# A change to a kernel

A Trainium2 kernel in Tile. Each change is traced through the code before it is run; then its result is given, and at the end why.

## The inputs

From the reference program:

~~~python
D_MODEL = 1024
BATCH = 1
SEQ = 256
DEPTH = 2
FOX_HEADS = 8
FOX_HEAD_DIM = 64
FOX_WIDTH = FOX_HEADS * FOX_HEAD_DIM
MLA_HEADS = 8
MLA_NOPE_DIM = 64
MLA_ROPE_DIM = 32
MLA_V_DIM = 64
MLA_WIDTH = MLA_HEADS * MLA_V_DIM
D_MIX = FOX_WIDTH + MLA_WIDTH
Q_LORA_RANK = 256
KV_LORA_RANK = 128
ROPE_THETA = 10000.0
IN_WIDTH = 3 * FOX_WIDTH + FOX_HEADS + Q_LORA_RANK + KV_LORA_RANK + MLA_ROPE_DIM
Q_BLOCK = 128
N_GROUPS = 8
EXPERTS_PER_GROUP = 4
N_EXPERTS = N_GROUPS * EXPERTS_PER_GROUP
TOP_K_IN_GROUP = 2
D_EXPERT = 256
EXPERT_BLOCK = 128
NORM_EPS = 1e-6
MIX_WIDTH = D_MODEL // 2
RET_HEAD_DIM = 128
RET_HEADS = MIX_WIDTH // RET_HEAD_DIM
RET_CHUNK = 128
ROPE_BASE = 10000.0
RWKV_HEAD_DIM = 64
RWKV_HEADS = MIX_WIDTH // RWKV_HEAD_DIM
DECAY_LORA = 64
AAA_LORA = 64
GATE_LORA = 128
CONV_WIDTH = 3
N_BRANCHES = 3
RET_COLS = 4 * MIX_WIDTH
RWKV_COLS = 3 * MIX_WIDTH + DECAY_LORA + AAA_LORA + GATE_LORA
CONV_COLS = 3 * MIX_WIDTH
N_GROUPS_2 = 4
TOP_K = 2
def setup_inputs(seed=0):
    out = dict(first_inputs(seed))
    for name, value in second_inputs(seed + 1).items():
        if name != "x":
            out[name + "_2"] = value
    return out
def setup_inputs(seed=0):
    import zlib
    import numpy as np
    out = dict(_drawn_inputs(seed))
    spreads = {}
    factors = {'q_norm': 2.889,
     'norm1_g_2': 3.206,
     'norm2_g_2': 3.994,
     'final_norm_g_2': 8.601,
     'b_ada_2': 2.672,
     'b_gate_2': 8.0,
     'ret_gn_g_2': 8.0,
     'rwkv_k_k_2': 17.804,
     'rwkv_gn_g_2': 29.979,
     'b_router_group_2': 22.755,
     'b_router_expert_2': 7.081}
    for name, (base, spread) in spreads.items():
        noise = np.random.default_rng([zlib.crc32(name.encode()), seed]).standard_normal(out[name].shape)
        drawn = base * np.exp(spread * noise) if base else spread * noise
        out[name] = __import__('jax').numpy.asarray(drawn.astype(out[name].dtype))
    for name, factor in factors.items():
        out[name] = (out[name] * factor).astype(out[name].dtype)
    return out
~~~

## The kernel

This version passes the check below. Parts that the changes do not touch are left out, as marked.

~~~python
import math
from contextlib import ExitStack, contextmanager, nullcontext
import numpy as np
import concourse.bass as bass
import concourse.tile as tile
from concourse import mybir
from concourse.bass import ds
F32 = mybir.dt.float32
BF = mybir.dt.bfloat16
F32R = mybir.dt.float32r
I32 = mybir.dt.int32
AF = mybir.ActivationFunctionType
OP = mybir.AluOpType
AX = mybir.AxisListType
PSUM = bass.MemoryType.PSUM
S, D = 256, 1024
NE = 32
CAP = 32
NOV = 16
BIG = 1e30
EPS = 1e-6
RINGS = dict(a=3, c=3, b1=3, b2=3, s1=8, e=2, s2=dict(s=8, d=6, t=3))
# ... lines 23 to 33 left out
P2, NP2 = _cols([("norm1", 8), ("norm2", 8)])
# ... lines 35 to 38 left out
ROT, NROT = _cols([("inv16", 16), ("inv64", 64)])
# ... lines 40 to 55 left out
def consts2():
# ... lines 57 to 59 left out
    blk = (p[:, None] // 64 == p[None, :] // 64)
# ... lines 61 to 72 left out
    return fill(ROT, NROT, dict(inv16=f(16), inv64=f(64)))
# ... lines 74 to 97 left out
        self.block, self.used = block, 0
    def tile(self, shape, dt=F32, name=None):
        n, size = int(np.prod(shape[1:])), 2 if dt == BF else 1
        v = self.block[:shape[0], self.used:self.used + -(-n // size)]
        self.used += -(-n // size)
        if dt == BF:
            v = v.bitcast(BF)[:, :n]
        names = "abc"[:len(shape) - 1]
        return v.rearrange(f"p ({' '.join(names)}) -> p {' '.join(names)}", **dict(zip(names, shape[1:])))
class Stream:
    def __init__(self, tc, engine):
        self.tc, self.last = tc, None
        self.engine, self.seq, self.next, self.head = engine, [], 0, 0
        self.pools, self.live, self.held = {}, {}, []
    def ring(self, name, pool, cap):
        self.pools[name] = (pool, cap)
# ... lines 114 to 116 left out
    def pump(self):
        while self.next < len(self.seq):
            rings, parts = self.seq[self.next]
            ring = next((r for r in rings if r in self.pools and self.live[r] < self.pools[r][1]), None)
# ... lines 121 to 135 left out
        for _ in range(n):
# ... lines 137 to 139 left out
class Kernel:
    def __init__(self, ctx, tc, a, out):
        self.ctx, self.tc, self.nc, self.a, self.out = ctx, tc, tc.nc, a, out
        nc = self.nc
        g = self.glob = ctx.enter_context(tc.tile_pool(name="glob", bufs=1, reuse_waits="tile"))
        self.st = Stream(tc, nc.sync)
        self.offset = {}
        self.nsplit, self.wbufs = 0, 2
        self.H = g.tile([128, 2, D], F32, name="H")
# ... lines 149 to 160 left out
        self.rstd = g.tile([128, 2], F32, name="rstd2")
    def ring(self, ctx, name, cap, pump=True, side=None):
        pool = ctx.enter_context(self.tc.tile_pool(name="ring" + name, bufs=cap, reuse_waits="tile", side=side))
# ... lines 164 to 168 left out
    def hold_pool(self, ctx, name):
        self.hold = name
        ctx.callback(lambda: self.st.pools.pop(name))
        return ctx.enter_context(self.tc.tile_pool(name="hold" + name, bufs=1, reuse_waits="tile"))
# ... lines 173 to 179 left out
    def split(self, pool, src, shape, tags=("wh", "wl"), pool_every=0):
# ... lines 181 to 187 left out
        eng = nc.gpsimd if pool_every and self.nsplit % pool_every == 0 else nc.vector
# ... lines 189 to 237 left out
    def out_proj(self, pool, psum, work, mg, gate_row, part, tag="t5", bufs=4):
        for c in range(2):
            w = self.st.get().rearrange("p (k c) -> p k c", k=8)
            units = self.tok_units(pool, psum, w, 512, mg)
            for kk in range(3):
                next(units)
                if c and kk == 1:
                    part(0)
            try:
                next(units)
# ... lines 248 to 252 left out
        part(1)
# ... lines 254 to 256 left out
    def rsqrt(self, pool, out, x, n):
        self.nc.gpsimd.tensor_tensor(out, x, self.c("m05")[:, :n], op=OP.pow)
    def row_rstd(self, sb, junk):
        nc = self.nc
        ss = sb.tile([128, 2], F32, name="ss")
        self.norm_square = nc.scalar.activation(junk[0], self.H[:, 0], AF.Square, accum_out=ss[:, 0:1])
        nc.vector.scalar_tensor_tensor(junk[1], self.H[:, 1], 1.0, self.H[:, 1], op0=OP.mult, op1=OP.mult,
                                       accum_out=ss[:, 1:2])
        ms = sb.tile([128, 2], F32, name="ms")
        nc.vector.tensor_scalar(ms, ss, 1.0 / D, EPS, op0=OP.mult, op1=OP.add)
        r = sb.tile([128, 2], F32, name="rstd")
        self.rsqrt(sb, r, ms, 2)
        return r
    def route_start(self, sb, psum, tag, wr, npart, bufs=1):
        self.rt = dict(wr=wr, n=wr.shape[2], ss=sb.tile([128, npart, 2], F32, name="rss"), part=0, npart=npart,
                       lt=psum.tile([128, 2, wr.shape[2]], F32, name="lt", tag=tag, bufs=bufs))
    def route_part(self, psum, tag, bufs, xT, junk, k0, nk):
        nc, rt = self.nc, self.rt
        for t in range(2):
            nc.scalar.activation(junk[:, :128 * nk], self.H[:, t, 128 * k0:128 * (k0 + nk)], AF.Square,
                                 accum_out=rt["ss"][:, rt["part"], t:t + 1])
        rt["part"] += 1
        for kk in range(0, nk, 2):
            p = psum.tile([128, 2, 2, 128], F32, name="pT", tag=tag, bufs=bufs)
            for i in range(2):
                for t in range(2):
                    k = k0 + kk + i
                    nc.tensor.transpose(p[:, i, t], self.H[:, t, 128 * k:128 * k + 128], self.ident)
# ... lines 285 to 294 left out
    def route_end(self, sb, row):
        nc, rt = self.nc, self.rt
        ss = sb.tile([128, 2], F32, name="rms2")
        nc.vector.tensor_reduce(ss, rt["ss"].rearrange("p n t -> p t n"), axis=AX.X, op=OP.add)
        nc.vector.tensor_scalar(ss, ss, 1.0 / D, EPS, op0=OP.mult, op1=OP.add)
        self.rsqrt(sb, self.rstd, ss, 2)
        L = self.logits[:, :, :rt["n"]]
        nc.vector.tensor_tensor(L, rt["lt"], self.rstd[:, :, None].to_broadcast([128, 2, rt["n"]]), op=OP.mult)
        if row is not None:
            nc.vector.tensor_tensor(L, L, row[:, None, :].to_broadcast([128, 2, rt["n"]]), op=OP.add)
    def normed(self, sb, work, psum, flat, hold, gain, shift=None):
        nc = self.nc
        r = self.row_rstd(sb, [flat("junk"), flat("junk")])
        dg = work.tile([128, 2, 128], F32, name="dg", tag="t5", bufs=3)
# ... lines 309 to 313 left out
        for kk in range(4):
            p = psum[kk % len(psum)].tile([128, 2, 2, 128], F32, name="pT", tag="mm")
            for i in range(2):
                for t in range(2):
                    k = 2 * kk + i
                    nc.tensor.matmul(p[:, i, t], lhsT=self.H[:, t, 128 * k:128 * k + 128], rhs=dg[:, t], start=True,
                                     stop=True)
            for i in range(2):
                k = 2 * kk + i
                h, l = hi[k // 4][:, k % 4], lo[k // 4][:, k % 4]
                src, g = p[:, i].rearrange("p t s -> p (t s)"), gain[:, k:k + 1]
                if shift is None:
                    self.norm_act = nc.scalar.activation(h, src, AF.Copy, scale=g)
                    self.norm_dve = nc.vector.scalar_tensor_tensor(l, src, g, h.bitcast(F32), op0=OP.mult, op1=OP.subtract)
                else:
                    b = shift[:, k:k + 1]
                    nc.scalar.activation(h, src, AF.Identity, scale=g, bias=b)
                    f = work.tile([128, 256], F32, name="hf", tag="shm")
                    if i:
                        nc.scalar.activation(f, src, AF.Identity, scale=g, bias=b)
# ... lines 334 to 336 left out
                out.append((h, l))
        return out
    def add_moe_loads(self, blk, l, rings):
        gu, dn = self.a[f"gu{blk}_{l}"], self.a[f"dn{blk}_{l}"]
        whole = lambda t: t
        if blk == 1:
            for p in range(NE // 2):
# ... lines 344 to 350 left out
                self.st.add(rings, [(lambda t, o=o, w=w: t[:, o:o + w], dn[e, :, i * w:(i + 1) * w])
                                    for w in [2048 // cut] for a, e in enumerate((2 * p, 2 * p + 1)) for i in range(cut)
# ... lines 353 to 365 left out
        for n in widths:
            src = self.a[name][o:o + 128 * n].rearrange("(p x) -> p x", p=128)
            self.st.add(rings, [(lambda t, n=n: t[:, :n], src)])
            o += 128 * n
        self.offset[name] = o
    def add_mixer1_loads(self, l):
# ... lines 372 to 401 stand in the diff
        names = "abc"[:len(shape)]
        pat = f"p z ({' '.join(names)}) -> p z {' '.join(names)}"
        kw = dict(zip(names, shape))
        for d, u, v, op in ((dst[0], x1, x2, OP.subtract), (dst[1], x2, x1, OP.add)):
            t = pool.tile([128, 2, n], F32, name="rot", tag=tag, bufs=bufs).rearrange(pat, **kw)
            self.nc.vector.tensor_tensor(t[:, 0], u, cos, op=OP.mult)
            self.nc.vector.tensor_tensor(t[:, 1], v, sin, op=OP.mult)
            nc.vector.tensor_tensor(d, t[:, 0], t[:, 1], op=op)
    def add_mixer2_loads(self, l, rings):
        self.add_tiles(f"wm2_{l}", [n for _, _, n in mixer2_tiles()], rings)
# ... lines 412 to 419 left out
    def ada(self, sc, z, bias, mod, work, psum):
# ... lines 421 to 429 left out
        part = work.tile([128, 512], F32, name="adapart", tag="t5", bufs=3)
        nc.scalar.copy(part, pa)
        pc = psum.tile([128, 4, 12], F32, name="padac", tag="ad", bufs=1)
        for i in range(4):
            nc.tensor.matmul(pc[:, i], lhsT=part[:, 128 * i:128 * i + 128], rhs=self.c("fold"), start=True, stop=True)
        mv, bv = (x.rearrange("p (c i) -> p c i", i=4) for x in (mod, bias))
# ... lines 436 to 445 left out
    def mixer2(self, l, prm, mod, cs, nslot, hold, spare, spare_ring, late_ring, gs2, row):
        nc, tc = self.nc, self.tc
        norm1 = prm[:, P2["norm1"][0]:P2["norm1"][0] + 8]
        cos, sin = cs
        with ExitStack() as ctx:
            slots = ctx.enter_context(tc.tile_pool(name="m2s", bufs=1, reuse_waits="tile"))
            early = ExitStack()
            eslots = early.enter_context(tc.tile_pool(name="m2e", bufs=nslot["s"], reuse_waits="tile", side="right"))
            sb = ctx.enter_context(tc.tile_pool(name="m2", bufs=1, reuse_waits="tile"))
            work = ctx.enter_context(tc.tile_pool(name="m2w", bufs=2, reuse_waits="tile"))
            psum = ctx.enter_context(tc.tile_pool(name="m2p", bufs=4, space=PSUM, reuse_waits="tile"))
# ... lines 457 to 461 left out
            t5 = lambda shape, name: work.tile(shape, F32, name=name, tag="t5", bufs=3)
# ... lines 463 to 477 left out
            nc.vector.scalar_tensor_tensor(gs, mod[:, 8:16], 1.0, norm1, op0=OP.add, op1=OP.mult)
            hT = self.normed(sb, work, [psum], flat, hold, gs, mod[:, 0:8])
# ... lines 480 to 485 left out
            def shifted(dst, w, c, mc):
                p = fproj(w, c)
                m = work.tile([128, 256], F32, name="shm", tag="shm")
                nc.scalar.activation(m, p, AF.Copy, scale=pv("mu")[:, mc:mc + 1])
# ... lines 490 to 492 left out
            def head_norm(x, nh, hd, eps, tag):
# ... lines 494 to 499 left out
                nc.scalar.activation(sq, x, AF.Square)
# ... lines 501 to 504 left out
                self.rsqrt(work, r.rearrange("p t h -> p (t h)"), va.rearrange("p t h -> p (t h)"), 2 * nh)
# ... lines 506 to 746 left out
            NA, MB, X, Y = ([None] * 2 for _ in range(4))
# ... lines 748 to 781 left out
            Ws = [carve([128, 8, 64]) for _ in range(2)]
# ... lines 783 to 804 left out
            for name, src in (("Vt", v_), ("Kt", kt), ("Bt", a_)):
                dst = tokp(name)
                toks.append(dst)
# ... lines 808 to 820 left out
            Sts = [carve([128, 4, 64]) for _ in range(2)]
            R, U, sl = (carve([128, 4, 64]) for _ in range(3))
# ... lines 823 to 859 left out
            self.st.ring(spare_ring, spare, 2)
# ... lines 861 to 873 left out
            late.append(yw)
            fill(1000)
            g1 = dflat("g1")
            self.row_of(psum, g1, mod[:, 16:24])
            ms = self.split_slot(dflat, mg[0]) + self.split_slot(dflat, mg[1])
            junk = flat("junk", F32, "t")
            self.route_start(sb, psum, "y", wr, 2)
            part = lambda c: self.route_part(psum, "ch", 2, flat("rT", F32, "t"), junk, 4 * c, 4)
            self.out_proj(work, psum, work, ms, g1, part, bufs=3)
            self.route_end(sb, row)
    def mixer1(self, l, prm, cst, bf, cs, nslot, hold, early, filler):
        nc, tc = self.nc, self.tc
        pv = lambda name: prm[:, P1[name][0]:P1[name][0] + P1[name][1]]
        cos, sin = cs
        with ExitStack() as ctx:
            slots = ctx.enter_context(tc.tile_pool(name="m1s", bufs=nslot, reuse_waits="tile"))
            sb = ctx.enter_context(tc.tile_pool(name="m1", bufs=1, reuse_waits="tile"))
            work = ctx.enter_context(tc.tile_pool(name="m1w", bufs=2, reuse_waits="tile"))
# ... lines 892 to 894 left out
            att = ctx.enter_context(tc.tile_pool(name="m1r", bufs=2, space=PSUM, reuse_waits="tile"))
            first = ExitStack()
            psum = first.enter_context(tc.tile_pool(name="m1p", bufs=2, space=PSUM, reuse_waits="tile"))
            tri, ones, cmask, sel = cst
            hT = self.normed(sb, work, [psum, att], flat, hold, pv("attn_norm"))
            wA = self.st.get()[:, :8 * 424].rearrange("p (k c) -> p k c", k=8)
            A = sb.tile([128, 2, 424], F32, name="A")
# ... lines 902 to 908 stand in the diff
                for c in range(4):
                    nc.scalar.activation(dst[:, c], self.feat_proj(work, psum, w, c, hT), AF.Copy, scale=sc)
                self.st.done()
            w = self.st.get().rearrange("p (k c) -> p k c", k=8)
            for t, p in enumerate(self.tok_proj(work, psum, w, 512, hT)):
                nc.vector.tensor_copy(fv[:, t], p)
# ... lines 915 to 932 left out
            for i in range(3):
                part = d3[:, :, 8 * i:8 * i + 8]
                nc.vector.tensor_copy(part, dd)
                if i < 2:
                    nc.vector.tensor_tensor(dd, dd, part, op=OP.subtract)
# ... lines 938 to 944 left out
            ss = sb.tile([128, 2, 2], F32, name="css")
            junk = work.tile([128, 256], F32, name="junk", tag="t5", bufs=3)
            for t in range(2):
                for i, (c0, n) in enumerate(((8, 256), (264, 128))):
                    with tc.issue_after(ln.ins):
                        nc.scalar.activation(junk[:, :n], A[:, t, c0:c0 + n], AF.Square, scale=n ** -0.5,
                                             accum_out=ss[:, t, i:i + 1])
            nc.vector.tensor_scalar(ss, ss, EPS, None, op0=OP.add)
            cr = sb.tile([128, 2, 2], F32, name="cr")
            self.rsqrt(sb, cr.rearrange("p a b -> p (a b)"), ss.rearrange("p a b -> p (a b)"), 4)
            for t in range(2):
                for i, (c0, n) in enumerate(((8, 256), (264, 128))):
# ... lines 957 to 959 left out
            for i, (dst, c0, g) in enumerate(((cqT[:, 0], 8, pv("q_norm")[:, 0:1]), (cqT[:, 1], 136, pv("q_norm")[:, 1:2]),
# ... lines 961 to 965 left out
            kpe = work.tile([128, 2, 4, 32], F32, name="kpe", tag="t5", bufs=3)
            self.rotate(work, (kpe[:, :, 0, 0:16], kpe[:, :, 0, 16:32]), A[:, :, 392:408], A[:, :, 408:424], cos, sin,
                        [2, 16], "t5", 3)
# ... lines 969 to 974 left out
            def feat_major(dst, lhs, rhs, scale):
# ... lines 976 to 978 left out
                nc.scalar.activation(dst, p, AF.Copy, scale=scale)
# ... lines 980 to 991 left out
            qr = work.tile([128, 2, 8, 32], F32, name="qr", tag="t5", bufs=3)
            pq4 = pq.rearrange("p t (h d) -> p (t h) d", h=8)
            qr4 = qr.rearrange("p t h d -> p (t h) d")
            for t in range(2):
                hh = slice(8 * t, 8 * t + 8)
                bc = lambda x: x[:, t:t + 1, :].to_broadcast([128, 8, 16])
                self.rotate(work, (qr4[:, hh, :16], qr4[:, hh, 16:]), pq4[:, hh, :16], pq4[:, hh, 16:], bc(cos), bc(sin),
                            [8, 16], "t5", 3)
# ... lines 1000 to 1011 left out
            def attention(psum, V, gain, scores, scale, ready):
                hi, lo = (flat(n, F32R).rearrange("p (c s) -> p c s", c=4) for n in ("mixh", "mixl"))
                sm = work.tile([128, 2, 8], F32, name="sm")
                def finish(pr, ox):
# ... lines 1016 to 1018 left out
                    p, g = p.rearrange("p t s -> p (t s)"), gain[:, pr:pr + 1]
                    nc.scalar.activation(hi[:, pr], p, AF.Copy, scale=g)
                    nc.vector.scalar_tensor_tensor(lo[:, pr], p, g, hi[:, pr].bitcast(F32), op0=OP.mult, op1=OP.subtract)
                    ready(pr, hi[:, pr], lo[:, pr])
                for pr in range(4):
                    ps = [psum.tile([128, 384], F32, name=f"psc{i}", tag="sc") for i in range(2)]
                    P = [work.tile([128, 384], F32, name=f"P{i}") for i in range(2)]
                    nm = work.tile([128, 2, 2], F32, name="nm")
                    for t, (q, c) in enumerate(span):
# ... lines 1028 to 1032 left out
                    for i in range(2):
                        for t, (q, c) in enumerate(span):
                            nc.vector.tensor_reduce(nm[:, i, t:t + 1], ps[i][:, c], axis=AX.X, op=OP.max)
                        nc.vector.tensor_scalar(nm[:, i], nm[:, i], -scale, None, op0=OP.mult)
                        for t, (q, c) in enumerate(span):
                            nc.scalar.activation(P[i][:, c], ps[i][:, c], AF.Exp, bias=nm[:, i, t:t + 1], scale=scale,
                                                 accum_out=sm[:, t, 2 * pr + i:2 * pr + i + 1])
                    PT = []
                    for i in range(2):
# ... lines 1042 to 1044 left out
                        PT.append(work.tile([128, 3, 128], F32, name="PT"))
# ... lines 1046 to 1059 left out
                    ms = work.tile([128, 2, 2], F32, name="oms")
# ... lines 1061 to 1085 left out
            psum = ctx.enter_context(tc.tile_pool(name="m1q", bufs=2, space=PSUM, reuse_waits="tile"))
# ... lines 1087 to 1107 left out
            def ready(pr, h, l):
                if pr == 0:
                    for j, x in enumerate(mixed):
# ... lines 1111 to 1113 left out
            junk = work.tile([128, 512], F32, name="junk", tag="t5", bufs=3)
            self.route_start(sb, att, "sc", wr, 2, 2)
            for c in range(2):
                for t in range(2):
                    self.add_out(work, acc[t][c], t, c, None)
                self.route_part(att, "mm", 2, flat("rT"), junk, 4 * c, 4)
            self.route_end(sb, None)
    def routing(self, blk, sb, small, psum):
        nc = self.nc
        ng, epg = MOE[blk]["ng"], MOE[blk]["epg"]
# ... lines 1124 to 1127 left out
        def first_max(x, m, w, name):
            im = iotam[:, None, :w].to_broadcast([128, 2, w])
            nc.vector.tensor_reduce(m, x, axis=AX.X, op=OP.max)
            c = small.tile([128, 2, w], F32, name=name + "c")
            nc.vector.tensor_tensor(c, x, m[:, :, None].to_broadcast([128, 2, w]), op=OP.is_equal)
            nc.vector.tensor_tensor(c, c, im, op=OP.mult)
            i = small.tile([128, 2], F32, name=name + "i")
            nc.vector.tensor_reduce(i, c, axis=AX.X, op=OP.min)
            o = small.tile([128, 2, w], F32, name=name + "o")
            nc.vector.tensor_tensor(o, im, i[:, :, None].to_broadcast([128, 2, w]), op=OP.is_equal)
            return o
        gm = small.tile([128, 2], F32, name="gm")
        sel = first_max(gl, gm, ng, "g")
        ge = small.tile([128, 2, ng], F32, name="ge")
        nc.vector.tensor_tensor(ge, gl, gm[:, :, None].to_broadcast([128, 2, ng]), op=OP.subtract)
        nc.scalar.activation(ge, ge, AF.Exp)
        gs = small.tile([128, 2], F32, name="gs")
        nc.vector.tensor_reduce(gs, ge, axis=AX.X, op=OP.add)
        pen = small.tile([128, 2, ng], F32, name="pen")
        nc.vector.tensor_scalar(pen, sel, BIG, -BIG, op0=OP.mult, op1=OP.add)
        elm = small.tile([128, 2, ng, epg], F32, name="elm")
# ... lines 1149 to 1151 left out
        m1 = small.tile([128, 2], F32, name="m1")
        o1 = first_max(elf, m1, NE, "a")
        el2 = small.tile([128, 2, NE], F32, name="el2")
        nc.vector.scalar_tensor_tensor(el2, o1, -2.0 * BIG, elf, op0=OP.mult, op1=OP.add)
        m2 = small.tile([128, 2], F32, name="m2")
        o2 = first_max(el2, m2, NE, "b")
        A = small.tile([128, 2, NE], BF, name="A")
        nc.vector.tensor_tensor(A, o1, o2, op=OP.add)
        e2 = small.tile([128, 2], F32, name="e2")
        nc.vector.tensor_tensor(e2, m2, m1, op=OP.subtract)
        nc.scalar.activation(e2, e2, AF.Exp)
        den = small.tile([128, 2], F32, name="den")
        nc.vector.scalar_tensor_tensor(den, e2, 1.0, gs, op0=OP.add, op1=OP.mult)
        g1 = small.tile([128, 2], F32, name="g1")
        nc.vector.reciprocal(g1, den)
        g2 = small.tile([128, 2], F32, name="g2")
        nc.vector.tensor_tensor(g2, g1, e2, op=OP.mult)
        G = sb.tile([128, 2, NE], F32, name="G")
        nc.vector.tensor_tensor(o1, o1, g1[:, :, None].to_broadcast([128, 2, NE]), op=OP.mult)
        nc.vector.tensor_tensor(o2, o2, g2[:, :, None].to_broadcast([128, 2, NE]), op=OP.mult)
        nc.vector.tensor_tensor(G, o1, o2, op=OP.add)
# ... lines 1173 to 1182 left out
        cnt = small.tile([NE, 1], F32, name="cnt")
        nc.vector.tensor_copy(cnt, pc)
        nb = small.tile([NE, 8], F32, name="nb")
# ... lines 1186 to 1194 left out
        return G, posm, nblk, nblk_bf, novf
    def gather(self, psum, xg, disp, gain, shift, w):
        nc = self.nc
        for half in range(2):
            p = psum.tile([128, 4, w], F32, name="pg", tag="ga")
            for i in range(4):
                k = 4 * half + i
                for t in range(2):
                    nc.tensor.matmul(p[:, i], lhsT=self.H[:, t, 128 * k:128 * k + 128], rhs=disp[:, t],
                                     start=t == 0, stop=t == 1)
            for i in range(4):
                k = 4 * half + i
                nc.scalar.activation(xg[:, k], p[:, i], AF.Identity, scale=gain[:, k:k + 1],
                                     bias=0.0 if shift is None else shift[:, k:k + 1])
    def hidden(self, work, psum, pgu):
        nc = self.nc
        hs = work.tile([128, 128], F32, name="hs", bufs=1)
        nc.scalar.activation(hs, pgu[:, :128], AF.Silu)
        nc.vector.tensor_tensor(hs, hs, pgu[:, 128:], op=OP.mult)
        ph = psum.tile([128, 128], F32, name="ph", tag="tr")
# ... lines 1215 to 1221 stand in the diff
            ringb = self.ring(ctx, "b", nring)
            sb = ctx.enter_context(tc.tile_pool(name="moe", bufs=1, reuse_waits="tile"))
            work = ctx.enter_context(tc.tile_pool(name="moew", bufs=2, reuse_waits="tile"))
            psum = ctx.enter_context(tc.tile_pool(name="moep", bufs=1, space=PSUM, reuse_waits="tile"))
            small = Carve(work.tile([128, D], F32, name="small", tag="Y"))
            G, posm, nblk, nblk_bf, novf = self.routing(blk, sb, small, psum)
            acc = [psum.tile([128, 512], F32, name=f"acc{j}", tag=f"acc{j}") for j in range(4)]
            units = NE // 2 if blk == 1 else NE
            per = 2 if blk == 1 else 4
            state = {}
            gate_row = None
            def prepare(q):
# ... lines 1234 to 1238 left out
                nc.vector.tensor_tensor(pick, disp.rearrange("p t e s -> p t (e s)"),
                                        self.rstd[:, :, None].to_broadcast([128, 2, 4 * CAP]), op=OP.mult)
                xg = work.tile([128, 8, 128], F32, name="xg", bufs=1)
                self.gather(psum, xg, pick, gain, shift, 128)
                state[q] = [xg, disp, work.tile([128, D], F32, name="Y")]
            def weigh(q):
                gd = work.tile([128, 2, 4, CAP], F32, name="gd", bufs=1)
                nc.gpsimd.tensor_tensor(gd, state[q][1], G[:, :, 4 * q:4 * q + 4, None].to_broadcast([128, 2, 4, CAP]),
                                        op=OP.mult)
                state[q][1] = gd
            def combine(q):
# ... lines 1250 to 1253 left out
                P = work.tile([128, 2, 128], F32, name="P")
# ... lines 1255 to 1260 left out
            def project(u, gus):
# ... lines 1262 to 1264 left out
                if blk == 1:
# ... lines 1266 to 1279 left out
            def down(u, dn, pgu):
                q, i = divmod(u, per)
                Y = state[q][2]
                es = [2 * i, 2 * i + 1] if blk == 1 else [i]
                hT = self.hidden(work, psum, pgu)
                nj = 2 if blk == 1 else 4
                dv = dn.rearrange("p (a j c) -> p a j c", a=len(es), j=nj)
                pd = psum.tile([128, 2, 256], F32, name="pd", tag="pd")
                for ab, e in enumerate(es):
# ... lines 1289 to 1296 left out
                for ab, e in enumerate(es):
# ... lines 1298 to 1300 left out
            for u in range(units - 1):
                q, i = divmod(u, per)
                if u == per:
                    tables = self.overflow_tables(sb, work, psum, G, posm, nblk, nblk_bf)
                gus = [self.st.get() for _ in range(2)]
# ... lines 1306 to 1314 left out
            if gate_col is not None:
                gate_row = work.tile([128, D], F32, name="gate_row", tag="Y")
                self.row_of(psum, gate_row, gate_col, tag="ga")
            def last():
                down(units - 1, dn, project(units - 1, gus))
                combine(NE // 4 - 1)
            def fetch(b):
                return self.overflow_fetch(blk, l, sb, work, psum, ringb, tables, gain, shift, b)
# ... lines 1323 to 1328 stand in the diff
                last()
                self.overflow_block(blk, work, psum, acc, fetched, Y)
                with tc.If(nv > 1):
                    with tc.For_i(1, nv, 1) as b:
                        self.overflow_block(blk, work, psum, acc, fetch(b), Y)
            with over.Else():
                last()
            self.st.last = None
            self.st.done(3)
            spare = [work.tile([128, D], F32, name="ygate", tag=g, bufs=b) for g, b in (("xg", 1), ("Y", 2))]
# ... lines 1339 to 1344 stand in the diff
        if gate_row is None:
            nc.vector.tensor_tensor(h, h, p, op=OP.add)
        else:
            y = part[:, 512 * c:512 * c + 512] if part is not None else work.tile([128, 512], F32, name="ygate", tag=tag,
                                                                                   bufs=bufs)
            nc.vector.tensor_tensor(y, p, gate_row[:, 512 * c:512 * c + 512], op=OP.mult)
            (nc.vector if t or tag == "t5" else nc.gpsimd).tensor_tensor(h, h, y, op=OP.add)
    def overflow_tables(self, ov, work, psum, G, posm, nblk, nblk_bf):
# ... lines 1353 to 1362 left out
        pos = ov.tile([NE, NOV], F32, name="relpos")
        nc.vector.tensor_scalar(pos, rel, 0.0, None, op0=OP.is_ge)
        nc.vector.tensor_tensor(hit, hit, pos, op=OP.mult)
# ... lines 1366 to 1368 left out
        pi = psum.tile([NE, 1], F32, name="pi", tag="tr")
        nc.tensor.matmul(pi, lhsT=self.tri_bf[:NE, :NE], rhs=self.ones_bf[:NE, 0:1], start=True, stop=True)
        nc.vector.tensor_copy(ids, pi)
# ... lines 1372 to 1383 left out
        for t in range(2):
            pt = psum.tile([NE, 2, 128], F32, name="ptg", tag="tr")
            nc.tensor.transpose(pt[:, 0], posm[:, t], self.ident)
            nc.tensor.transpose(pt[:, 1], G[:, t], self.ident)
            pgt.append(work.tile([128, 2, 128], F32, name="P")[:NE])
# ... lines 1389 to 1398 left out
    def overflow_fetch(self, blk, l, sb, work, psum, ringb, tables, gain, shift, b):
# ... lines 1400 to 1402 left out
        sl = slice(0, 1) if b is None else ds(b, 1)
# ... lines 1404 to 1410 left out
        gu, dn = self.a[f"gu{blk}_{l}"], self.a[f"dn{blk}_{l}"]
        tiles = []
        if blk == 1:
            w = ringb.tile([128, 4096], F32, name="wb", tag="wb")
            nc.sync.dma_start(w, gu[ds(ev, 1)].rearrange("a p x -> p (a x)"))
            tiles.append(w)
            d = ringb.tile([128, 4096], F32, name="wb", tag="wb")
            nc.sync.dma_start(d[:, :2048], dn[ds(ev, 1)].rearrange("a p x -> p (a x)"))
        else:
            for i in range(2):
                w = ringb.tile([128, 4096], F32, name="wb", tag="wb")
                nc.sync.dma_start(w, gu[ds(ev, 1), i].rearrange("a p x -> p (a x)"))
                tiles.append(w)
            d = ringb.tile([128, 4096], F32, name="wb", tag="wb")
# ... lines 1425 to 1429 left out
        nc.vector.tensor_tensor(gdo, disp, gcol.to_broadcast([128, 2, CAP]), op=OP.mult)
        nc.vector.tensor_tensor(disp, disp, self.rstd[:, :, None].to_broadcast([128, 2, CAP]), op=OP.mult)
        xo = work.tile([128, 8, CAP], F32, name="xo", tag="pick", bufs=1)
        self.gather(psum, xo, disp, gain, shift, CAP)
# ... lines 1434 to 1436 left out
        P = work.tile([128, 2, 128], F32, name="P")[:CAP]
        nc.scalar.copy(P, pt)
        return tiles, d, xo, P
    def overflow_block(self, blk, work, psum, acc, fetched, Y):
        nc = self.nc
        tiles, d, xo, P = fetched
        Yo = Y[:CAP]
        nj = 2 if blk == 1 else 4
        pgu = psum.tile([128, 256], F32, name="pgu", tag="gu")
        for k in range(8):
            w = tiles[0] if blk == 1 else tiles[k // 4]
            kw = 8 if blk == 1 else 4
# ... lines 1449 to 1464 left out
                nc.tensor.matmul(pd[32 * jo:32 * jo + 32], lhsT=hT[:, 32 * jj:32 * jj + 32],
                                 rhs=dv[:, jj, 256 * jo:256 * jo + 256], start=jj == 0,
                                 stop=jj == nj - 1)
        for jo in range(4):
            nc.vector.tensor_copy(Yo[:, 256 * jo:256 * jo + 256], pd[32 * jo:32 * jo + 32])
        for c in range(2):
# ... lines 1471 to 1501 stand in the diff
            self.add_mixer1_loads(l)
            self.add_moe_loads(1, l, "pq"[l] + "bac")
        for l in range(2):
            self.add_mixer2_loads(l, "xy"[l] + "ef"[l] + "c")
            self.add_moe_loads(2, l, "rs"[l] + "xy"[l] + "ef"[l] + "bc")
        self.ring(self.ctx, "c", RINGS["c"], pump=False)
        with ExitStack() as ctx:
            prms = ctx.enter_context(tc.tile_pool(name="prm1", bufs=1, reuse_waits="tile"))
            self.inv = prms.tile([128, NROT], F32, name="inv")
            self.pos = prms.tile([128, 4], I32, name="pos")
            cs1 = [prms.tile([128, 2, 16], F32, name=n) for n in ("cos16", "sin16")]
            early.append((self.inv, a["rot"]))
            for i, n in enumerate(("pos1", "pos2")):
                early.append((self.pos[:, 2 * i:2 * i + 2], a[n].rearrange("o (t p) -> p (o t)", p=128)))
            small = {}
            for name, n in (("b_ada", 96), ("cvec", 8)):
                small[name] = prms.tile([128, n], F32, name=name)
                early.append((small[name], a[name]))
            self.cvec = small["cvec"]
            prm1 = []
            for l in range(2):
                prm1.append(prms.tile([128, NP1], F32, name=f"prm1{l}"))
                (early.append if l else lambda x: nc.sync.dma_start(*x))((prm1[l], a["prm1"][l]))
            c1 = prms.tile([128, NC1], F32, name="c1")
            nc.sync.dma_start(c1, a["c1"])
            self.st.seq[0][1].extend((lambda t, d=d: d, src) for d, src in early)
            cv = lambda name: c1[:, C1[name][0]:C1[name][0] + C1[name][1]]
            cmask = prms.tile([128, 128], BF, name="cmask")
            nc.gpsimd.tensor_copy(cmask, cv("cmask"))
            sel = prms.tile([24, 8], BF, name="sel24")
            nc.gpsimd.tensor_copy(sel, cv("sel24")[:24])
            cst = (cv("tri_i"), self.c("one").to_broadcast([128, 128]), cmask, sel)
# ... lines 1534 to 1559 stand in the diff
                held = ExitStack()
                gs2 = prms.tile([128, 8], F32, name="gs2")
                o = P2["norm2"][0]
                nc.vector.scalar_tensor_tensor(gs2, mod[:, 32:40], 1.0, prm[:, o:o + 8], op0=OP.add, op1=OP.mult)
                hold = self.hold_pool(held, "rs"[l])
                spare = held.enter_context(tc.tile_pool(name="spare", bufs=2, reuse_waits="tile"))
# ... lines 1566 to 1574 stand in the diff
    x = {n: np.ascontiguousarray(v) for n, v in inp.items()}
    o = dict(core=core_consts(), c1=consts1(), c2=consts2(), decay=decay_consts(), rot=rot_consts(),
             x=x["x"].reshape(S, D), pos1=x["positions"].reshape(1, S), pos2=x["positions_2"].reshape(1, S),
             cvec=np.ascontiguousarray(_feat(x["c_2"])), fin1=x["final_norm"].reshape(1, D),
             fin2=x["final_norm_g_2"].reshape(1, D))
    wu = pack_wu(x["w_uq"], x["w_ukv"])
    o["b_ada"] = np.concatenate([_feat(x["b_ada_2"][l]) for l in range(2)], 1)
    o["rows"] = np.concatenate([np.concatenate([x["b_f"][l], x["b_router_group_2"][l], x["b_router_expert_2"][l]])
                                for l in range(2)]).reshape(1, 88)
    prm1, prm2 = np.zeros((2, 128, NP1), np.float32), np.zeros((2, 128, NP2), np.float32)
# ... lines 1585 to 1591 left out
    for l in range(2):
# ... lines 1593 to 1595 left out
        o[f"wm2_{l}"] = np.concatenate([lay(x[n][l][c] if n == "w_branch_2" else x[n][l][:, c[0]:c[1]])
                                        for n, c, _ in mixer2_tiles()])
# ... lines 1598 to 1601 left out
        for name, src in (("norm1", "norm1_g"), ("norm2", "norm2_g"), ("b_gate", "b_gate"), ("ret_gn", "ret_gn_g"),
                          ("mu", "rwkv_mu"), ("w0", "rwkv_w0"), ("a0", "rwkv_a0"), ("k_k", "rwkv_k_k"),
                          ("k_a", "rwkv_k_a"), ("r_k", "rwkv_r_k"), ("gn", "rwkv_gn_g"), ("conv", "conv_w")):
            put(*((prm2, P2) if name in P2 else (mix2, M2)), l, name, _feat(x[src + "_2"][l]))
# ... lines 1606 to 1610 left out
        o[f"dn1_{l}"] = x["w_down"][l].reshape(NE, 2, 128, D).transpose(0, 2, 1, 3).reshape(NE, 128, 2048)
        g, u = (x[n][l].reshape(NE, 2, 4, 128, 4, 128) for n in ("w_exp_gate_2", "w_exp_up_2"))
        o[f"gu2_{l}"] = np.stack([g, u], 5).transpose(0, 1, 3, 2, 4, 5, 6).reshape(NE, 2, 128, 4096)
        o[f"dn2_{l}"] = x["w_exp_down_2"][l].reshape(NE, 4, 128, D).transpose(0, 2, 1, 3).reshape(NE, 128, 4096)
    o["prm1"], o["prm2"], o["mix2"] = prm1, prm2.transpose(1, 0, 2).reshape(128, -1), mix2
    return {n: np.ascontiguousarray(v) for n, v in o.items()}
def kernel(**inputs):
# ... lines 1618 to 1621 left out
    for name, v in _pack({n: np.asarray(v) for n, v in inputs.items()}).items():
        arrays[f"in_{name}"] = v
        aps[name] = nc.dram_tensor(f"in_{name}", v.shape, mybir.dt.from_np(v.dtype), kind="ExternalInput").ap()
    out = nc.dram_tensor("out", (1, S, D), F32, kind="ExternalOutput").ap()
# ... lines 1626 to 1630 left out
~~~

## The check

Each version is built for the chip and then run in the instruction-level simulator with its race detector on. The run must end, and the outputs must be finite and agree with the reference within bounds. A version can fail by a data race, a semaphore race, a deadlock, NaN or inf, wrong values, a read of memory that it has not written, or a refusal by the build. The simulator fills memory that was never written with NaN and refuses most reads of bytes that still belong to an earlier tile. Tile gives a tile its slot at its first write; tiles of one tag take their slots in the order in which the code first writes them, while other ready work may be reordered; a deadlock over slots is found when the kernel is built.

## Change 1, to the kernel above

~~~diff
--- before.py
+++ after.py
@@ -372,30 +372,29 @@
         self.add_tiles(f"wm1_{l}", [8 * (c1 - c0) for c0, c1 in IN1] + [2560], "ac")
         self.add_tiles(f"wada_{l}", [4096] * 12, "ac")
         self.add_tiles(f"wm1_{l}", [4096] * 2, "ac")
-    def rotary_tables(self, blk, name, n, out):
+    def rotary_tables(self, work, blk, name, n, out):
         nc = self.nc
         c, s = out
         o = ROT[name][0]
         inv = self.inv
-        with self.tc.tile_pool(name="rott", bufs=1, reuse_waits="tile") as sb:
-            pf = c[:, 0, :2]
-            nc.vector.tensor_copy(pf, self.pos[:, 2 * blk:2 * blk + 2])
-            ang = sb.tile([128, 2, n], F32, name="ang")
-            for t in range(2):
-                nc.vector.tensor_scalar(ang[:, t], inv[:, o:o + n], pf[:, t:t + 1], None, op0=OP.mult)
-            k = sb.tile([128, 2, n], F32, name="turns")
-            nc.vector.tensor_scalar(k, ang, 1.0 / (2.0 * math.pi), 12582912.0, op0=OP.mult, op1=OP.add)
-            nc.vector.tensor_scalar(k, k, -12582912.0, None, op0=OP.add)
-            for part in (6.28125, 0.0019353071693331003, 1.0253131677018246e-11):
-                nc.vector.scalar_tensor_tensor(ang, k, -part, ang, op0=OP.mult, op1=OP.add)
-            lim = 3.1415925
-            nc.vector.tensor_scalar(ang, ang, lim, -lim, op0=OP.min, op1=OP.max)
-            nc.scalar.activation(s, ang, AF.Sin)
-            neg = k
-            nc.vector.tensor_scalar(neg, ang, -1.0, None, op0=OP.mult)
-            nc.vector.tensor_tensor(ang, ang, neg, op=OP.min)
-            nc.vector.tensor_scalar(ang, ang, math.pi / 2, None, op0=OP.add)
-            nc.scalar.activation(c, ang, AF.Sin)
+        pf = c[:, 0, :2]
+        nc.vector.tensor_copy(pf, self.pos[:, 2 * blk:2 * blk + 2])
+        ang = work.tile([128, 2, n], F32, name="ang", tag="t5", bufs=3)
+        for t in range(2):
+            nc.vector.tensor_scalar(ang[:, t], inv[:, o:o + n], pf[:, t:t + 1], None, op0=OP.mult)
+        k = work.tile([128, 2, n], F32, name="turns", tag="t5", bufs=3)
+        nc.vector.tensor_scalar(k, ang, 1.0 / (2.0 * math.pi), 12582912.0, op0=OP.mult, op1=OP.add)
+        nc.vector.tensor_scalar(k, k, -12582912.0, None, op0=OP.add)
+        for part in (6.28125, 0.0019353071693331003, 1.0253131677018246e-11):
+            nc.vector.scalar_tensor_tensor(ang, k, -part, ang, op0=OP.mult, op1=OP.add)
+        lim = 3.1415925
+        nc.vector.tensor_scalar(ang, ang, lim, -lim, op0=OP.min, op1=OP.max)
+        nc.scalar.activation(s, ang, AF.Sin)
+        neg = k
+        nc.vector.tensor_scalar(neg, ang, -1.0, None, op0=OP.mult)
+        nc.vector.tensor_tensor(ang, ang, neg, op=OP.min)
+        nc.vector.tensor_scalar(ang, ang, math.pi / 2, None, op0=OP.add)
+        nc.scalar.activation(c, ang, AF.Sin)
     def rotate(self, pool, dst, x1, x2, cos, sin, shape, tag, bufs):
         nc = self.nc
         n = int(np.prod(shape))
@@ -902,7 +901,7 @@
             for t, p in enumerate(self.tok_proj(work, psum, wA, 424, hT)):
                 nc.scalar.copy(A[:, t], p)
             self.st.done()
-            early()
+            early(work)
             qT, kT, fv = feat("fqT"), feat("fkT"), tokm("fv")
             for dst, sc in ((qT, 0.125), (kT, 1.0)):
                 w = self.st.get().rearrange("p (k c) -> p k c", k=8)
@@ -1215,7 +1214,7 @@
         nc.tensor.transpose(ph, hs, self.ident)
         nc.vector.tensor_copy(hs, ph)
         return hs
-    def moe(self, blk, l, gain, shift, gate_col, nring):
+    def moe(self, blk, l, gain, shift, gate_col, nring, final):
         nc, tc = self.nc, self.tc
         iota = self.c("iota")
         with ExitStack() as ctx:
@@ -1323,6 +1322,7 @@
             gus = [self.st.get() for _ in range(2)]
             dn = self.st.get()
             Y = state[NE // 4 - 1][2]
+            block = self.final_block(blk, ringb, final) if final is not None else None
             nv = nc.values_load(novf[0:1, 0:1], min_val=0, max_val=NOV - 1)
             with tc.If(nv > 0) as over:
                 fetched = fetch(None)
@@ -1339,6 +1339,9 @@
             for c in range(2):
                 for t in range(2):
                     self.add_out(work, acc[2 * t + c], t, c, gate_row, part=spare[t])
+            if final is not None:
+                small = [G[:, 0, 2 * i:2 * i + 2] for i in range(3)]
+                self.final_norm(block, block[:, 3 * D:], small, blk == 2)
     def add_out(self, work, p, t, c, gate_row, tag="ygate", bufs=2, part=None):
         nc = self.nc
         h = self.H[:, t, 512 * c:512 * c + 512]
@@ -1471,31 +1474,35 @@
             for t in range(2):
                 nc.tensor.matmul(acc[2 * t + c], lhsT=P[:, t], rhs=Yo[:, 512 * c:512 * c + 512],
                                  start=False, stop=True, skip_group_check=True)
-    def final_norm(self, gain, last):
-        nc, tc = self.nc, self.tc
-        with tc.tile_pool(name="fin", bufs=1, reuse_waits="tile") as sb:
-            row = sb.tile([128, D], F32, name="frow")
-            nc.scalar.dma_start(row, gain.to_broadcast([128, D]))
-            ss = sb.tile([128, 2], F32, name="ss")
-            gained = []
-            for t in range(2):
-                junk = sb.tile([128, D], F32, name=f"fx{t}")
-                nc.scalar.activation(junk, self.H[:, t], AF.Square, accum_out=ss[:, t:t + 1])
-                gained.append(sb.tile([128, D], F32, name=f"fg{t}"))
-                nc.vector.tensor_tensor(gained[t], self.H[:, t], row, op=OP.mult)
-            ms = sb.tile([128, 2], F32, name="ms")
-            nc.vector.tensor_scalar(ms, ss, 1.0 / D, EPS, op0=OP.mult, op1=OP.add)
-            r = sb.tile([128, 2], F32, name="rstd")
-            self.rsqrt(sb, r, ms, 2)
-            nc.scalar.activation(self.H[:, 0], gained[0], AF.Copy, scale=r[:, 0:1])
-            nc.vector.tensor_scalar(self.H[:, 1], gained[1], r[:, 1:2], None, op0=OP.mult)
-            if last:
-                for t, eng in enumerate((nc.scalar, nc.sync)):
-                    eng.dma_start(self.out[0, 128 * t:128 * t + 128], self.H[:, t])
+    def final_block(self, blk, ringb, gain):
+        if blk == 1:
+            pool, tag = ringb, "wb"
+        else:
+            ring = next(r for r, (_, cap) in self.st.pools.items() if r != "b" and self.st.live[r] < cap)
+            pool, tag = self.st.pools[ring][0], "w" + ring
+        block = pool.tile([128, 4096], F32, name=tag, tag=tag)
+        self.nc.scalar.dma_start(block[:, :D], gain.to_broadcast([128, D]))
+        return block
+    def final_norm(self, block, junk, small, last):
+        nc = self.nc
+        row, *gained = (block[:, D * i:D * i + D] for i in range(3))
+        ss, ms, r = small
+        for t in range(2):
+            nc.scalar.activation(junk, self.H[:, t], AF.Square, accum_out=ss[:, t:t + 1])
+            nc.vector.tensor_tensor(gained[t], self.H[:, t], row, op=OP.mult)
+        nc.vector.tensor_scalar(ms, ss, 1.0 / D, EPS, op0=OP.mult, op1=OP.add)
+        self.rsqrt(None, r, ms, 2)
+        nc.scalar.activation(self.H[:, 0], gained[0], AF.Copy, scale=r[:, 0:1])
+        nc.vector.tensor_scalar(self.H[:, 1], gained[1], r[:, 1:2], None, op0=OP.mult)
+        if last:
+            for t, eng in enumerate((nc.scalar, nc.sync)):
+                eng.dma_start(self.out[0, 128 * t:128 * t + 128], self.H[:, t])
     def run(self):
         nc, tc, a, g = self.nc, self.tc, self.a, self.glob
         rows = g.tile([128, 2, 44], F32, name="rows")
         early = [(rows, a["rows"].to_broadcast([128, 88]).rearrange("p (l n) -> p l n", l=2))]
+        prm2 = g.tile([128, 2, NP2], F32, name="prm2")
+        early.append((prm2, a["prm2"].rearrange("p (l n) -> p l n", l=2)))
         cs2 = [g.tile([128, 2, 64], F32, name=n) for n in ("cos64", "sin64")]
         mods = [g.tile([128, 48], F32, name=f"mod{l}") for l in range(2)]
         for l in range(2):
@@ -1534,26 +1541,23 @@
             self.ring(ctx, "a", RINGS["a"])
             for l in range(2):
                 prm = prm1[l]
-                def early():
+                def early(w):
                     if l == 0:
                         with tc.issue_after(self.norm_act.ins), tc.issue_after(self.norm_dve.ins):
-                            self.rotary_tables(0, "inv16", 16, cs1)
+                            self.rotary_tables(w, 0, "inv16", 16, cs1)
                 def filler(w, p):
                     with tc.issue_after(self.norm_act.ins), tc.issue_after(self.norm_dve.ins):
                         if l == 0:
-                            self.rotary_tables(1, "inv64", 64, cs2)
+                            self.rotary_tables(w, 1, "inv64", 64, cs2)
                         sc, z = self.silu_taps(w)
                     self.ada(sc, z, small["b_ada"][:, 48 * l:48 * l + 48], mods[l], w, p)
                 o = P1["ffn_norm"][0]
                 with ExitStack() as held:
                     hold = self.hold_pool(held, "pq"[l])
                     self.mixer1(l, prm, cst, rows[:, l, :8], cs1, RINGS["s1"], hold, early, filler)
-                    self.moe(1, l, prm[:, o:o + 8], None, None, RINGS["b1"])
-            self.final_norm(a["fin1"], False)
+                    self.moe(1, l, prm[:, o:o + 8], None, None, RINGS["b1"], a["fin1"] if l else None)
         with ExitStack() as ctx:
             prms = ctx.enter_context(tc.tile_pool(name="prm2", bufs=1, reuse_waits="tile"))
-            prm2 = prms.tile([128, 2, NP2], F32, name="prm2")
-            nc.scalar.dma_start(prm2, a["prm2"].rearrange("p (l n) -> p l n", l=2))
             for l in range(2):
                 prm = prm2[:, l]
                 mod = mods[l]
@@ -1566,9 +1570,9 @@
                 held.callback(lambda name="xy"[l]: self.st.pools.pop(name))
                 self.mixer2(l, prm, mod, cs2, RINGS["s2"], hold, spare, "xy"[l], lambda: self.ring(held, "ef"[l], RINGS["e"], side="right"),
                             gs2, rows[:, l, 8:])
-                self.moe(2, l, gs2, mod[:, 24:32], mod[:, 40:48], RINGS["b2"])
+                self.moe(2, l, gs2, mod[:, 24:32], mod[:, 40:48], RINGS["b2"],
+                         a["fin2"] if l else None)
                 held.close()
-            self.final_norm(a["fin2"], True)
 def _feat(v):
     return v.reshape(-1, 128).T
 def _pack(inp):
~~~

### Trace

1. Hunks in order.
- `rotary_tables`: pool `rott` goes; `ang` and `turns` come from `work`, tag `t5`, `bufs=3`.
- `mixer1`: `early(work)`.
- `moe`: new argument `final`; `final_block` is called before `values_load` and `tc.If`; `final_norm` is called after the `add_out` loop, with `small` cut from `G`.
- `final_block`: one `[128, 4096]` F32 tile from `ringb` (tag `wb`) or from a stream ring (tag `"w" + ring`); scalar-queue DMA into `block[:, :D]`.
- `final_norm`: `row`, `gained`, `junk` are quarters of `block`; pool `fin` goes.
- `run`: `prm2` moves to `glob` and to the `early` load list; new call arguments; the two old `final_norm` calls go.

2. Tag `t5` in `rotary_tables`. The pool passed is `m1w`, where the printed `t5` tiles (`dg`, `junk`, `kpe`, `qr`, `adapart`, and `rot` through `rotate`) all carry `bufs=3`, so the count agrees. Sizes: n=16 gives 128 bytes per partition, n=64 gives 512; `junk [128, 512]` is 2048 bytes, so the slot does not grow. Are three slots enough? At `early(work)`, `dg` has been read for the last time by the matmuls of `normed`, which need nothing from the rotary code. `ang` and `k` are live together, taking two slots; `k` ends at the `OP.min`, `ang` at the cosine `Sin`. Neither waits on a later `t5` tile. The call site of `filler` is left out, so other live `t5` tiles there cannot be counted. `ang[:, t]` is written for t=0,1 before the whole read, and `k` is written whole.

3. `prm2`. It is appended to `early`, and `self.st.seq[0][1].extend(... early)` puts it in the first stream entry. `early` is rebound to a function only after that line. Readers are `gs2` and `norm1` in block 2, long after the write. Growth of `glob` is 2×16×4 = 128 bytes per partition; the total cannot be formed from the printed lines.

4. Arithmetic of `final_norm`. `block` columns: 0..1023 `row`, 1024..2047 `gained[0]`, 2048..3071 `gained[1]`, 3072..4095 `junk`. Each quarter is written before it is read: `row` by the DMA, `gained[t]` by `tensor_tensor`; `junk` is only written. `G[:, 0, 0:2]`, `[2:4]`, `[4:6]` are `ss`, `ms`, `r`, disjoint F32 SBUF views; `G = sb.tile(...)` lives in pool `moe`, still open. Earlier readers `weigh` and `overflow_tables` precede the writes, and Tile orders accesses to one tile. Whether `accum_out` adds to old contents matters now that `G` holds gates; the Trainium skill's page "ScalarE activation tables: per-element evaluation and per-set limits" has the sum formed in the engine's accumulator, and `ss`, `css`, `rss`, `sm` are never zeroed in this kernel, which points to an overwrite. `rsqrt` ignores its `pool` argument, and GpSimd sees only SBUF operands. The calls come at l=1 after `add_out`, the same place in the dataflow as before, with `last` true for `blk == 2`.

5. Slots of tag `wb`, block 1, layer 1. The pool is `ring(ctx, "b", nring)` with `bufs=cap` = `RINGS["b1"]` = 3. The stream also draws from ring `b`: `add_moe_loads(1, l, "pq"[l] + "bac")`. At the new call, `gus` (two tiles) and `dn` (one) are held until `last()`, which runs inside both `If` and `Else`. `ring = next(r for r in rings if ... live < cap)` picks the first ring with room, in order q, b, a, c for the units before the last.
Inside the `If`, `fetch(None)` takes two `wb` tiles for block 1 (`w` and `d`), both live until `overflow_block`, which comes after `last()`.

6. How many `b` slots did the passing code leave free at the `If`? For block 2, `overflow_fetch` takes three `wb` tiles (two `w`, one `d`) before `last()`, and `b2` = 3. All three slots must then be free of `gus` and `dn`, or the passing kernel would lock. So the last unit's loads in block 2 do not sit in ring `b`, and no later load can either, since the next entries use rings `x`/`y`, `e`/`f`, `c`. The lines that arrange this (within 353 to 365) are left out. For block 1 the constraint only says that at most one of the three held tiles sits in `b`: 1 + 2 = 3.

7. After the change, block 1 layer 1 adds `block`, first written before the `If` and live until `final_norm`. If none of the last three loads is in `b`: 1 + 2 = 3 slots, which fits. If one is in `b`: 1 + 1 + 2 = 4 against 3, `d` waits for a slot that frees only in `last()`. `last()` does not read `w` or `d`; its `project` and `down` need `gus`, `dn` and PSUM tags, but `overflow_fetch` also uses PSUM tags `ga` and `tr` ahead of it without depending on `d`, so `last()` could run and free the slot. The ring choice for those three loads is in unprinted lines; the split in `final_block` (ring `b` for block 1, `r != "b"` for block 2) matches the count 2+1 against 3+0.

8. The loop `For_i(1, nv, 1)`: each trip fetches two `wb` tiles. With `block` holding one slot, two remain; the earlier `w`, `d` end at the first `overflow_block`, and `gus`, `dn` end at `last()`. Trip 1, a middle trip and trip nv−1 each need exactly 2 of 2. That closes.

9. Block 2, layer 1. `self.st.pools` holds `c` (cap 3, open for the whole kernel), hold `s`, spare `y` (cap 2), late ring `f` (cap 2), `b`; `a` closed with the first `ExitStack`. No load follows in the sequence, so live tiles are at most the three held. Dictionary order puts `c` first; it is picked unless all three held tiles are in it, and then `y` or `f` has room. Does the hold entry `s` break the unpacking `(_, cap)`? `pump` reads `self.pools[r][1]` and `self.live[r]` for the same names, so the form agrees. Does the tag match? `overflow_fetch` uses `wb` for ring `b`, which fits `"w" + ring`; the stream's own `tile()` line is left out. With `live < cap`, one slot is free once its earlier readers finish, and the size 16 KiB per partition equals the `4096` F32 loads, so no growth. `self.st.live` is not raised, which is harmless with the sequence spent.

10. Engine neighbours. The new DMA sits on the scalar queue before the `If`. It waits for a slot whose last readers are matmuls of earlier units; these need ScalarE work (`Silu`, `gather`) traced before the DMA, so no cycle forms. The removed pools `fin` and `rott` carried only reuse waits on their own bytes. The output DMAs read `self.H` after its last write, tracked on that tile.

11. Weighing. No fault is certain on the printed lines. The riskiest new access is `block` taking a `wb` slot across the `If` in block 1; it is closed by `bufs=cap` = 3 against the two tiles of `overflow_fetch`, provided the last three loads stay out of ring `b` or free in `last()`. Second is `t5` pressure at the unseen `filler` call. Either would show as a slot deadlock at build. The forecast is a pass.

Verdict before the run: it passes the check (chance of passing: 62 in 100).

### Result

The version deadlocked.

~~~text
DeadlockException: Deadlock detected!
Tile wc_6884 (needed by I-6885, InstDMACopy from kernel.py::126) is waiting for a slot of tag 'wc' (without tag= or offset=, a tile's tag is its name) of pool 'ringc' (bufs=3); all of that tag's slots are held by wc_6236, wc_6316, wc_6419.
Tile wb_6541 (needed by I-6520, BassTileConditionalBlock from kernel.py::1327) is waiting for a slot of tag 'wb' (without tag= or offset=, a tile's tag is its name) of pool 'ringb' (bufs=3); only 1 of that tag's slots is held (by wb_6504), but this control-flow block can't start until as many are free as its body uses.
If the tiles on a line above must be live at the same time, raise bufs= for their tag or give some of them another tag.
  line 1630, in kernel: with tile.TileContext(nc, schedule_with_timeline_sim=True) as tc:
~~~

## Trying a fix

The second line is `ringb` in `moe`: `wb_6541` stands behind the conditional block at 1327. One of three slots is held, by `wb_6504`, likely `block`, written before the `If` and read until `final_norm`. Two are free, yet the body cannot start, so it reserves more than the two of one fetch: `fetch(None)` and `fetch(b)` write four `wb` tiles in block 1, and all three slots are wanted. `pool, tag = ringb, "wb"` set this off. The first line likely follows: `wc_6884` needs a slot of `ringc`, all three held, and releases need `last()`. `block` needs a slot outside `ringb` that no body or later load takes. Ring `a` stays open, and mixer 2 and MoE 2 loads never name it; `c` is full.

~~~diff
--- before.py
+++ after.py
@@ -1477,5 +1477,5 @@
     def final_block(self, blk, ringb, gain):
         if blk == 1:
-            pool, tag = ringb, "wb"
+            pool, tag = self.st.pools["a"][0], "wa"
         else:
             ring = next(r for r, (_, cap) in self.st.pools.items() if r != "b" and self.st.live[r] < cap)
~~~

All three `wb` slots are free at the block 1 `If` again, and no `wa` tile is written inside it. No ring grows. The main risk is that the last three loads all sit in ring `a`; the full `ringc` and `wc_6884`, likely pumped by `done(3)`, speak for at least one in `c`. Block 2 picks a ring other than `b`, but its tag rests on left-out lines. A hidden fault in the `t5` tiles or the `glob` space remains possible. Chance of passing: 80 in 100.

The patched version passed the check.

The pass confirms that `block` in the `wb` slot caused the deadlock and that ring `a` has a slot for it; it does not show which rings the last three loads use, since those lines are left out, and the patched version was not run on a chip. The patch cures the fault for the check and gives up no part of the change. The forecast's "No `wa` tile is written inside it" holds for the printed body.

## Why change 1 failed

The deciding rule comes from the message: for a tag none of whose slots is already held by the body's own tiles, a control-flow block starts only when as many slots are free as its body uses. Uses are summed over the body, nested `For_i` included, up to the size of the ring; the message gives no count, but the printed body writes four `wb` tiles, at most two of them live at once, and two free slots were too few here, which fits a sum and not a peak.

Before the change the same `If` asked for the same slots, but no `wb` tile lived past it. Any held earlier were released by work traced ahead of the `If`, so all of `RINGS["b1"]` came free at its entry. With `block` in ring `a`, that is so again.

On a chip. The build stops while the instructions are being ordered, so no program exists and nothing reaches a chip.

The trace in hindsight. Steps 7 and 8 reached the right tag and closed it wrongly. Step 7 says "1 + 2 = 3 slots, which fits"; step 8 says each trip needs "exactly 2 of 2. That closes." Both counted tiles live at one instant and assumed that slots are handed out and reused one at a time inside the `If`.

Step 6 is right that block 2 needs all three slots free. Step 7's escape, "`last()` could run and free the slot", fails because the block never starts. Step 11 repeats the error when it calls the `wb` risk "closed by `bufs=cap` = 3 against the two tiles of `overflow_fetch`". The `t5` worry of step 11 is no fault: the patched version keeps those lines and passes.

To carry over. When a change makes a tile live at the entry of a `tc.If` and not released before it, count every allocation of its tag in the whole body, nested loops included, not only those live at once. Check that the slots the body uses (here all of `bufs`) are free at entry while the new tile is held.
